# A change to a kernel

A Trainium2 kernel in raw Bass. Each change is traced through the code before it is run; then its result is given, and at the end why.

## The inputs

From the reference program:

~~~python
D_MODEL = 1024
BATCH = 1
SEQ = 256
DEPTH = 2
N_MIXERS = 3
BLOCK = 128
RMS_EPS = 1e-6
SWA_HEADS = 16
SWA_KV_HEADS = 2
SWA_HEAD_DIM = 64
SWA_WINDOW = 128
REL_BUCKETS = 32
REL_MAX_DIST = 128
SB_HEADS = 16
SB_HEAD_DIM = 64
MLA_HEADS = 16
MLA_NOPE_DIM = 64
MLA_ROPE_DIM = 32
MLA_V_DIM = 64
MLA_Q_RANK = 384
MLA_KV_RANK = 256
ROPE_THETA = 10000.0
FFN_DIM = 2816
N_EXPERTS = 8
TOP_K = 2
EXPERT_DIM = 3584
kernel_name = 'hybrid_swa_stickbreak_mla_moe_trunk'
_drawn_inputs = setup_inputs
def setup_inputs(seed: int = 0) -> dict:
    key = jax.random.key(seed)
    ks = jax.random.split(key, 24)
    f32 = jnp.float32
    nA, nB, nC = _n_layers_of(0), _n_layers_of(1), _n_layers_of(2)
    n_dense, n_moe = len(range(0, DEPTH, 2)), len(range(1, DEPTH, 2))
    def w(k, shape, fan_in):
        return jax.random.normal(k, shape, f32) * (fan_in ** -0.5)
    def gain(k, shape):
        return 1.0 + 0.02 * jax.random.normal(k, shape, f32)
    qkv_a = (SWA_HEADS + 2 * SWA_KV_HEADS) * SWA_HEAD_DIM
    mla_down = MLA_Q_RANK + MLA_KV_RANK + MLA_ROPE_DIM
    return {
        'x': jax.random.normal(ks[0], (BATCH, SEQ, D_MODEL), f32),
        'rel_bias': 0.5 * jax.random.normal(ks[1], (REL_BUCKETS, SWA_HEADS), f32),
        'attn_norm': gain(ks[2], (DEPTH, D_MODEL)),
        'ffn_norm': gain(ks[3], (DEPTH, D_MODEL)),
        'final_norm': gain(ks[4], (D_MODEL,)),
        'swa_w_qkv': w(ks[5], (nA, D_MODEL, qkv_a), D_MODEL),
        'swa_b_qkv': 0.02 * jax.random.normal(ks[6], (nA, qkv_a), f32),
        'swa_sinks': 0.5 * jax.random.normal(ks[7], (nA, SWA_HEADS), f32),
        'swa_w_o': w(ks[8], (nA, SWA_HEADS * SWA_HEAD_DIM, D_MODEL), SWA_HEADS * SWA_HEAD_DIM),
        'sb_w_qkv': w(ks[9], (nB, D_MODEL, 3 * SB_HEADS * SB_HEAD_DIM), D_MODEL),
        'sb_w_o': w(ks[10], (nB, SB_HEADS * SB_HEAD_DIM, D_MODEL), SB_HEADS * SB_HEAD_DIM),
        'mla_w_down': w(ks[11], (nC, D_MODEL, mla_down), D_MODEL),
        'mla_q_norm': gain(ks[12], (nC, MLA_Q_RANK)),
        'mla_w_uq': w(ks[13], (nC, MLA_Q_RANK, MLA_HEADS * (MLA_NOPE_DIM + MLA_ROPE_DIM)), MLA_Q_RANK),
        'mla_kv_norm': gain(ks[14], (nC, MLA_KV_RANK)),
        'mla_w_ukv': w(ks[15], (nC, MLA_KV_RANK, MLA_HEADS * (MLA_NOPE_DIM + MLA_V_DIM)), MLA_KV_RANK),
        'mla_w_o': w(ks[16], (nC, MLA_HEADS * MLA_V_DIM, D_MODEL), MLA_HEADS * MLA_V_DIM),
        'ffn_w_gate': w(ks[17], (n_dense, D_MODEL, FFN_DIM), D_MODEL),
        'ffn_w_up': w(ks[18], (n_dense, D_MODEL, FFN_DIM), D_MODEL),
        'ffn_w_down': w(ks[19], (n_dense, FFN_DIM, D_MODEL), FFN_DIM),
        'moe_router': w(ks[20], (n_moe, D_MODEL, N_EXPERTS), D_MODEL),
        'moe_w_gate': w(ks[21], (n_moe, N_EXPERTS, D_MODEL, EXPERT_DIM), D_MODEL),
        'moe_w_up': w(ks[22], (n_moe, N_EXPERTS, D_MODEL, EXPERT_DIM), D_MODEL),
        'moe_w_down': w(ks[23], (n_moe, N_EXPERTS, EXPERT_DIM, D_MODEL), EXPERT_DIM),
    }
def setup_inputs(seed=0):
    import zlib
    import numpy as np
    out = dict(_drawn_inputs(seed))
    spreads = {}
    factors = {'final_norm': 2.872, 'swa_sinks': 5.349}
    for name, (base, spread) in spreads.items():
        noise = np.random.default_rng([zlib.crc32(name.encode()), seed]).standard_normal(out[name].shape)
        drawn = base * np.exp(spread * noise) if base else spread * noise
        out[name] = __import__('jax').numpy.asarray(drawn.astype(out[name].dtype))
    for name, factor in factors.items():
        out[name] = (out[name] * factor).astype(out[name].dtype)
    return out
~~~

## The kernel

This version passes the check below. Parts that the changes do not touch are left out, as marked.

~~~python
from contextlib import ExitStack
import numpy as np
import concourse.bass as bass
from concourse import mybir
F32 = mybir.dt.float32
F32R = mybir.dt.float32r
I32 = mybir.dt.int32
ALU = mybir.AluOpType
ACT = mybir.ActivationFunctionType
AX = mybir.AxisListType
P = 128
SEQ, D = 256, 1024
TB = SEQ // P
DT = D // P
HALF = 512
DH = D // HALF
H, HD = 16, 64
FT = H * HD // P
KV = 2
WINDOW = 128
GROUP = 4
# ... lines 22 to 24 left out
E, EDIM = 8, 3584
BLOCKS = EDIM // HALF
BT = HALF // P
CAP = P
PASSES = -(-SEQ // CAP)
# ... lines 30 to 32 left out
SOFT_TOP = 30.0
NORM_ORDER = [(tb, dh) for dh in range(DH) for tb in range(TB)]
HALF_T = DT // 2
RAW = 7
SPLIT = 3
FFN_BLOCKS = -(-FFN_TILES // BT)
# ... lines 39 to 43 left out
def unit_ends():
    ends, at = [], {}
    def add(name, *keys):
# ... lines 47 to 53 stand in the diff
            add(("ffn", kind, b), *([("fy", DH - 1, TB - 1)] if short else [None, None]))
        else:
# ... lines 56 to 63 stand in the diff
            add(("moe", kind, b), None, ("y", DH - 1) if b == BLOCKS - 1 else None)
# ... lines 65 to 67 left out
ENDS, AT = unit_ends()
N_MOE = AT["moe"]
MOE_UNITS = len(ENDS) - N_MOE
# ... lines 71 to 73 left out
def end(name):
    n = AT[name]
    later = [v for v in list(AT.values()) + [len(ENDS)] if v > n]
    return min(later) - 1
# ... lines 78 to 98 left out
class Uses:
    def __init__(self):
        self.at, self.fills, self.frees, self.next = {}, [0] * 8, [0] * 8, 0
    def use(self, key, bank=None, counted=True):
        if bank is None:
            bank = self.next
            self.next = (bank + 1) % 8
# ... lines 106 to 111 stand in the diff
    def transposed(name):
# ... lines 113 to 116 left out
    for j in range(FT // 2):
        u.use(("q", j))
        if j == 1:
            for n in range(4):
# ... lines 121 to 139 stand in the diff
            u.use(("fg", b, c), c)
            u.use(("fu", b, c), 2 + c)
    for tb in range(TB):
        for dh in range(DH):
            u.use(("fy", dh, tb), 4 + 2 * tb + dh)
    transposed("hT2")
    for j in range(FT // 2):
# ... lines 147 to 156 stand in the diff
        u.use(("oT1", n), 6 + n % 2)
    for dh in range(DH):
        for tb in range(TB):
            u.use(("wo1", dh, tb))
# ... lines 161 to 168 stand in the diff
        u.use(("u", b), 2 + b % 2)
        if b == 0:
            u.use("gates", 7)
        else:
            u.use(("hidT", b - 1), 6 + (b - 1) % 2)
# ... lines 174 to 188 stand in the diff
    def __init__(self, engine, sem):
        self.engine, self.sem, self.n, self.i, self.each = engine, sem, 0, None, 0
    def mark(self, instruction):
        instruction.then_inc(self.sem, 1)
        self.n += 1
    def settle(self):
        self.engine.wait_ge(self.sem, self.n if self.i is None else self.i * self.each + self.n)
    def loop(self, i, each):
        self.i, self.each, self.start = i, each, self.n
    def end(self):
        assert self.n - self.start == self.each, (self.n - self.start, self.each)
def build(nc, a):
    ctx = ExitStack()
    with ctx:
        def sb(name, shape, dt=F32):
            return ctx.enter_context(nc.sbuf_tensor(name, shape, dt))
        def sem(name):
            return ctx.enter_context(nc.semaphore(name))
        raw = [sb(f"raw{n}", [P, HALF_T, HALF]) for n in range(RAW)]
# ... lines 208 to 216 left out
        hid_high = sb("hid_high", [P, 2 * HALF], F32R)
        hid_low = sb("hid_low", [P, 2 * HALF], F32R)
# ... lines 219 to 247 left out
        crowd = sb("crowd", [P, 8])
        posm = sb("posm", [P, TB, E])
        comb = sb("comb", [P, TB, E])
        pcol = sb("pcol", [P, TB, 1])
        ccol = sb("ccol", [P, TB, 1])
        n_items = sb("n_items", [P, 1], I32)
        ident = consts[:, C_IDENT:C_IDENT + P]
        tri = consts[:, C_TRI:C_TRI + P]
        before = consts[:, C_BEFORE:C_BEFORE + P]
# ... lines 257 to 271 left out
        soft = [work[:, n * 768:(n + 1) * 768].rearrange("p (a k) -> p a k", a=2) for n in range(2)]
        fail = [work[:, (2 + n) * 768:(3 + n) * 768].rearrange("p (a k) -> p a k", a=2) for n in range(2)]
        stick = [work[:, (4 + n) * 768:(5 + n) * 768].rearrange("p (a k) -> p a k", a=2) for n in range(2)]
# ... lines 275 to 286 left out
        gates = work[0:CAP, w0:w0 + SEQ]
        y_sb = qT[0:CAP, 0:D // SEQ, :].rearrange("p t s -> p (t s)")
        bank = ctx.enter_context(nc.psum_tensor("bank", [P, 8, HALF], F32))
# ... lines 290 to 321 left out
        z_ready = sem("z_ready")
        clamped_ready = sem("clamped_ready")
        soft_ready = sem("soft_ready")
        fail_ready = sem("fail_ready")
        stick_used = sem("stick_used")
        masks_ready = sem("masks_ready")
        gap_ready = sem("gap_ready")
        gap_exp = sem("gap_exp")
# ... lines 330 to 336 stand in the diff
        trunk_done = sem("trunk_done")
# ... lines 338 to 342 left out
        def begin(pe, key, i=None):
            b, _, n = USES[key]
            if looped(key):
                pe.wait_ge(psum_free[b], i * FREES[b] + n)
            elif n > 0:
                pe.wait_ge(psum_free[b], n)
            return bank[:, b, :]
        def filled(ins, key):
            ins.then_inc(psum_full[USES[key][0]], 1)
        def full(eng, key, i=None):
            b, n, _ = USES[key]
            eng.wait_ge(psum_full[b], i * FILLS[b] + (n + 1) if looped(key) else n + 1)
            return bank[:, b, :]
        def freed(ins, key):
            ins.then_inc(psum_free[USES[key][0]], 1)
        def taken(eng, key, i=None):
            b, _, n = USES[key]
            eng.wait_ge(psum_free[b], i * FREES[b] + (n + 1) if looped(key) else n + 1)
        def used(eng, n, i=None):
            key = ENDS[n]
            if key is not None:
                full(eng, key, i)
            elif n < N_MOE:
                eng.wait_ge(units_used, COUNTED[n])
            else:
                eng.wait_ge(units_used, i * MOE_COUNTED + COUNTED[n])
# ... lines 369 to 371 left out
        for kind in ("gate", "up"):
            for n in range(2):
                narrow[AT[("ffn", kind, FFN_BLOCKS - 1)] + n] = FFN - (FFN_BLOCKS - 1) * HALF
        def make_high(act, n, i=None):
# ... lines 376 to 387 stand in the diff
            dve.wait_ge(high_done, through(n, i))
            c = narrow.get(n, HALF)
            nc.vector.tensor_tensor(low[n % SPLIT][:, :, 0:c], raw[n % RAW][:, :, 0:c],
                                    high[n % SPLIT][:, :, 0:c].bitcast(F32), ALU.subtract).then_inc(low_done, 1)
# ... lines 392 to 395 left out
        def _(sp):
            for tb in range(TB):
                sp.dma_start(x[:, tb, :], a["x"][0, tb * P:(tb + 1) * P, :]).then_inc(x_loaded[tb], 16)
            sp.dma_start(gain_row[:, :], a["attn_norm"][0:1].to_broadcast([P, D])).then_inc(gain_loaded, 16)
            def load(n, dst, src, i=None):
                if i is not None or n >= RAW:
                    sp.wait_ge(low_done, through(n - RAW, i))
                sp.dma_start(dst, src).then_inc(raw_full[n % RAW], 16)
            def columns(n, w, c0, c1, i=None):
                for k in range(2):
# ... lines 406 to 411 stand in the diff
                    load(n + k, by_rows(raw[(n + k) % RAW]), w[lo:lo + 2 * P, :].rearrange("(t p) n -> p t n", p=P), i)
            w = a["swa_w_qkv"][0]
            for n in range(3):
                columns(AT["qkv0"] + 2 * n, w, n * HALF, min((n + 1) * HALF, w.shape[1]))
                if n == 0:
                    sp.dma_start(bias_tiles[:, :], a["swa_b_qkv"][0, 0:(H + KV) * HD].rearrange("(t p) -> t p", p=P)).then_inc(biases_loaded, 16)
# ... lines 418 to 432 stand in the diff
                    whole = a["moe_w_" + kind][0]
# ... lines 434 to 439 left out
            sp.wait_ge(items_ready, 1)
# ... lines 441 to 462 left out
        def _(act):
            def load_gain(k):
                row = [None, a["ffn_norm"][0:1], a["attn_norm"][1:2], a["ffn_norm"][1:2],
                       a["final_norm"].rearrange("(o d) -> o d", o=1)][k]
                act.wait_ge(h_ready, TB * DH * k)
# ... lines 468 to 473 left out
            def split_to(n):
                while highs[0] <= n:
                    make_high(act, highs[0])
                    highs[0] += 1
# ... lines 478 to 495 left out
            def input_part_high(name, j):
                b = full(act, (name, j))
                nc.scalar.copy(inT_high[:, 2 * j:2 * j + 2, :].rearrange("p t s -> p (t s)"), b).then_inc(input_high_ready, 1)
# ... lines 499 to 510 left out
            act.dma_start(hankel.rearrange("p (h k) -> p h k", h=H),
                          bass.AP(bias_dram, 1, [[1, P], [2 * WINDOW, H], [1, WINDOW]])).then_inc(hankel_loaded, 16)
# ... lines 513 to 521 left out
            for g in range(H // GROUP + 3):
                if g < H // GROUP:
                    s, m = score[g % 3], g % 3
                    act.wait_ge(max_ready, g + 1)
                    for n in range(GROUP):
                        for tb, c0, c1 in ((1, 0, 2 * P), (0, 2 * P, 3 * P)):
                            nc.scalar.activation(s[:, n, c0:c1], s[:, n, c0:c1], ACT.Exp,
                                                 bias=shift[:, m, tb, n:n + 1],
                                                 accum_out=row_sum[:, m, tb, n:n + 1])
                    nc.scalar.activation(sink_exp[:, m, :, :], sink_gap[:, m, :, :], ACT.Exp).then_inc(exp_done, 1)
                if g >= 3:
                    input_part_high("oT0", g - 3)
                if 2 <= g < H // GROUP + 2:
# ... lines 535 to 540 stand in the diff
            input_high("hT1")
            load_gain(2)
            def ffn_high(b):
                cols = 2 * HALF if b < FFN_BLOCKS - 1 else HALF
# ... lines 545 to 548 left out
                nc.scalar.copy(hid_high[:, 0:cols], f_prod[:, 0:cols]).then_inc(f_high_ready, 1)
# ... lines 550 to 564 left out
            for j in range(FT // 2):
# ... lines 566 to 600 stand in the diff
                b = full(act, (name, q), i)
                nc.scalar.copy(gathered_high[:, 4 * q:4 * q + 4, :],
                               b.rearrange("p (t s) -> p t s", t=4)).then_inc(gathered_high_ready, 1)
            def item(i, last):
# ... lines 605 to 611 stand in the diff
                        make_high(act, N_MOE + done, i)
# ... lines 613 to 621 left out
                    elif kind == "down" and b == BLOCKS - 2:
                        hidden_high(BLOCKS - 1)
                        if not last:
                            for q in range(2):
                                gathered_part("gather", q, i)
# ... lines 627 to 632 stand in the diff
            items = act.value_load(n_items[0:1, 0:1], min_val=E, max_val=PASSES * E)
# ... lines 634 to 644 left out
        def _(dve):
# ... lines 646 to 648 left out
            def split_to(n):
                while lows[0] <= n:
                    make_low(dve, lows[0])
                    lows[0] += 1
            def add_to_x(key, tb, dh, i=None):
                b = full(dve, key, i)
                part = x[:, tb, dh * HALF:(dh + 1) * HALF]
                ins = V.tensor_tensor(part, part, b, ALU.add)
                freed(ins, key)
                return ins
            def norm(k, name=None, units=()):
                def inverse_root(tb, sums):
# ... lines 661 to 663 left out
                    V.tensor_scalar(meansq[:, tb:tb + 1], meansq[:, tb:tb + 1], 1.0 / D, EPS, ALU.mult,
                                    ALU.add).then_inc(meansq_ready, 1)
# ... lines 666 to 727 left out
            V.tensor_scalar(mask_scale[:, :], ident, -MASKED, None, ALU.mult).then_inc(masks_ready, 1)
# ... lines 729 to 731 left out
            for g in range(H // GROUP + 3):
                if g < H // GROUP:
# ... lines 734 to 752 left out
                    V.tensor_tensor(sink_gap[:, m, :, :], shift[:, m, :, :], ms, ALU.subtract).then_inc(max_ready, 1)
                if 1 <= g <= H // GROUP:
# ... lines 755 to 760 left out
                    for tb, c0, c1 in ((1, 0, 2 * P), (0, 2 * P, 3 * P)):
                        inv = inverse[:, m, tb, :].unsqueeze(2).to_broadcast([P, GROUP, c1 - c0])
# ... lines 763 to 770 stand in the diff
                cols = 2 * HALF if b < FFN_BLOCKS - 1 else HALF
                dve.wait_ge(f_high_ready, b + 1)
                V.tensor_tensor(hid_low[:, 0:cols], f_prod[:, 0:cols], hid_high[:, 0:cols].bitcast(F32),
                                ALU.subtract).then_inc(f_low_ready, 1)
# ... lines 775 to 790 left out
            for j in range(FT // 2):
                split_to(AT["q1"] + j // 2 * 2 + SPLIT)
                b = full(dve, ("q1", j))
# ... lines 794 to 826 stand in the diff
            def wide(v):
                return v.unsqueeze(2).to_broadcast([P, TB, E])
            dsc = desc.unsqueeze(1).to_broadcast([P, TB, E])
            R = [route[:, n, :, :] for n in range(12)]
            K = [picks[:, n, :] for n in range(12)]
# ... lines 832 to 842 left out
            link(V.scalar_tensor_tensor(R[3], R[1], -3e38, logits, ALU.mult, ALU.add))
# ... lines 844 to 881 stand in the diff
                    freed(V.tensor_tensor(hid_low[:, 0:HALF], bank[:, USES[("hidT", b)][0], :],
                                          hid_high[:, 0:HALF].bitcast(F32), ALU.subtract), ("hidT", b))
                for tb in range(TB):
# ... lines 885 to 891 stand in the diff
                        make_low(dve, N_MOE + done, i)
# ... lines 893 to 895 left out
                    elif kind == "up":
# ... lines 897 to 899 left out
                        if b == 0 and not last:
                            dve.wait_ge(weighted_ready, i + 1)
# ... lines 902 to 915 stand in the diff
            items = dve.value_load(n_items[0:1, 0:1], min_val=E, max_val=PASSES * E)
# ... lines 917 to 921 left out
            V.memset(crowd[:, 0:1], 0.0).then_inc(trunk_done, 1)
            dve.wait_ge(final_sumsq, TB)
            V.tensor_scalar(meansq[:, :], sumsq[:, :, 0], 1.0 / D, EPS, ALU.mult, ALU.add).then_inc(final_meansq, 1)
            dve.wait_ge(final_root, 1)
            dve.wait_ge(gain_loaded, 16 * 5)
            V.reciprocal(rstd[:, :], root[:, :]).then_inc(final_rstd, 1)
            dve.wait_ge(final_rstd, 1)
            for tb in range(TB):
                V.scalar_tensor_tensor(h[:, tb, :], x[:, tb, :], rstd[:, tb:tb + 1], gain_row[:, :],
                                       ALU.mult, ALU.mult).then_inc(result_ready, 1)
        @block.tensor
        def _(pe):
# ... lines 934 to 941 left out
            def product(out, left, right, start, stop, **kw):
                mm(out, left[0], right[0], start, False, **kw)
                mm(out, left[0], right[1], False, False, **kw)
                return mm(out, left[1], right[0], False, stop, **kw)
# ... lines 946 to 965 left out
            def transposed_h(k):
                transposed(h, f"hT{k}", lambda n: pe.wait_ge(h_ready, TB * DH * k + n))
                arriving.extend((f"hT{k}", j) for j in range(4))
            def from_heads(k):
                arriving.extend((f"oT{k}", j) for j in range(4))
# ... lines 971 to 980 stand in the diff
                            b = begin(pe, key) if k == 0 else bank[:, USES[key][0], :]
                            for t in range(HALF_T):
                                ins = product(b, inputs(HALF_T * k + t, tokens(tb)), (w[0][:, t, :], w[1][:, t, :]),
                                              k == 0 and t == 0, k == 1 and t == HALF_T - 1)
# ... lines 985 to 990 stand in the diff
                    for j, key in enumerate(keys):
                        b = begin(pe, key) if k == 0 else bank[:, USES[key][0], :]
                        for s in range(2):
                            for t in range(HALF_T):
                                cols = slice((2 * j + s) * P, (2 * j + s + 1) * P)
# ... lines 996 to 1036 left out
            def swa_scores(g):
                kv = g * GROUP // (H // KV)
                taken(pe, ("q", g))
                for half in range(2):
                    p0 = half * HD
                    for kind, tb, n in (("s1", 1, 2 * P), ("s0", 0, P)):
                        b = begin(pe, (kind, g, half))
                        for j in range(2):
                            ins = mm(b[:, j * n:(j + 1) * n], qT[p0:p0 + HD, 2 * g + j, tb * P:(tb + 1) * P],
                                     kT_swa[p0:p0 + HD, kv, 0:n], True, True)
                        filled(ins, (kind, g, half))
            def swa_transpose(g):
                s = score[g % 3].rearrange("p a k -> p (a k)")
                pe.wait_ge(probs_ready, g + 1)
                for t in range(3):
                    b = begin(pe, ("pT", g, t))
                    for c in range(4):
                        ins = nc.tensor.transpose(b[:, c * P:(c + 1) * P], s[:, (4 * t + c) * P:(4 * t + c + 1) * P], ident)
                    filled(ins, ("pT", g, t))
            def swa_values(g):
                kv = g * GROUP // (H // KV)
                for t in range(3):
                    taken(pe, ("pT", g, t))
                b = begin(pe, ("oT0", g)).rearrange("p (j s) -> p j s", j=2)
                for half in range(2):
                    for tb, parts in ((0, ((2, 0),)), (1, ((0, 0), (1, 1)))):
                        for c, kb in parts:
                            ins = mm(b[half * HD:(half + 1) * HD, :, tb * P:(tb + 1) * P],
                                     v_swa[:, kb, kv * HD:(kv + 1) * HD], probT[:, 2 * half:2 * half + 2, c, :],
                                     c == parts[0][0], c == parts[-1][0])
# ... lines 1067 to 1081 stand in the diff
                pe.wait_ge(f_low_ready, b + 1)
                for k in range(end(("ffn", "down", b)) - n0 + 1):
                    w = unit(n0 + k)
                    wh, wl = by_rows(w[0]), by_rows(w[1])
                    for tb in range(TB):
                        for s in range(2):
                            for dh in range(DH):
                                key = ("fy", dh, tb)
                                first = b == 0 and k == 0 and s == 0
                                last = b == FFN_BLOCKS - 1 and s == 1
# ... lines 1092 to 1105 left out
            transposed_h(2)
# ... lines 1107 to 1113 stand in the diff
                for half in range(2):
                    p0 = half * HD
                    b = begin(pe, ("z", n, half))
                    mm(b[:, 0:SEQ], kT[p0:p0 + HD, n, 0:P], qT[p0:p0 + HD, n, :], True, False, skip_group_check=True)
                    mm(b[:, SEQ:SEQ + P], kT[p0:p0 + HD, n, P:SEQ], qT[p0:p0 + HD, n, P:SEQ], False, False,
                       skip_group_check=True)
                    for c in (0, SEQ):
                        ins = mm(b[:, c:c + P], mask_scale[:, :], mask_tri[:, :], False, False, skip_group_check=True)
                ins.then_inc(z_ready, 1)
            def sb_sums(n):
                pe.wait_ge(fail_ready, n + 1)
# ... lines 1125 to 1131 left out
            def sb_values(n):
# ... lines 1133 to 1148 left out
                    filled(ins, key)
# ... lines 1150 to 1159 stand in the diff
            from_heads(1)
# ... lines 1161 to 1186 left out
            def gate_or_up(kind, b, i):
                n0, key = AT[("moe", kind, b)], (kind[0], b)
# ... lines 1189 to 1194 stand in the diff
                                      (w[0][:, t, :], w[1][:, t, :]), tt == 0, tt == DT - 1)
# ... lines 1196 to 1205 left out
            def expert_down(b, i):
                n0 = AT[("moe", "down", b)]
                taken(pe, ("hidT", b), i)
# ... lines 1209 to 1229 stand in the diff
                    elif b < BLOCKS - 1:
# ... lines 1231 to 1239 left out
                    elif kind == "down" and b == BLOCKS - 2:
                        transposed_hidden(BLOCKS - 1, i)
                        if not last:
                            pe.wait_ge(place_ready, i + 2)
# ... lines 1244 to 1255 stand in the diff
            pe.wait_ge(place_ready, 1)
            gather("first gather")
            pe.wait_ge(items_ready, 1)
# ... lines 1259 to 1277 left out
~~~

## The check

Each version is built for the chip and then run in the instruction-level simulator with its race detector on. The run must end, and the outputs must be finite and agree with the reference within bounds. A version can fail by a data race, a semaphore race, a deadlock, NaN or inf, wrong values, a read of memory that it has not written, or a refusal by the build. The simulator fills memory that was never written with NaN and refuses most reads of bytes that still belong to an earlier tile. The race detector takes semaphore waits and drains, with what follows from them, as order. Queue order serves between TensorE's matmuls and transposes, except in the row-tile case below; on another engine it does not order a compute instruction's write after an earlier compute instruction's read, whatever the distance. It also counts as data races, when nothing orders them, two engines on one PSUM bank and 32-partition quadrant, reads included; two matmuls from different row tiles of one tiling mode into one bank and quadrant; and two Pool instructions in which different Q7 cores both read or both write the same 16 partitions, the cores being counted from each operand's start partition. A wait on an engine's compute instruction covers its earlier compute instructions. Most reads of SBUF or PSUM bytes last written under another tensor's name are refused, padding included.

## Change 1, to the kernel above

~~~diff
--- before.py
+++ after.py
@@ -47,7 +47,7 @@
         at[name] = len(ends)
         ends.extend(keys)
     add("qkv0", None, ("q", 1), None, ("q", 3), None, "v")
-    add("wo0", None, ("wo0", 0, TB - 1), None, ("wo0", 1, TB - 1))
+    add("wo0", None, None, ("wo0", 0, TB - 1), ("wo0", 1, TB - 1))
     for kind, b in block_order(FFN_BLOCKS):
         short = b == FFN_BLOCKS - 1
         if kind == "down":
@@ -56,8 +56,8 @@
             add(("ffn", kind, b), None, ("f" + kind[0], b, 0 if short else 1))
     add("q1", None, ("q1", 1), None, ("q1", 3))
     add("k1", None, ("k1", 1), None, ("k1", 3))
-    add("v1", None, ("v1", 0, TB - 1), None, ("v1", 1, TB - 1))
-    add("wo1", None, ("wo1", 0, TB - 1), None, ("wo1", 1, TB - 1))
+    add("v1", None, None, ("v1", 0, TB - 1), ("v1", 1, TB - 1))
+    add("wo1", None, None, ("wo1", 0, TB - 1), ("wo1", 1, TB - 1))
     at["moe"] = len(ends)
     for kind, b in block_order(BLOCKS):
         if kind == "down":
@@ -106,6 +106,12 @@
         self.at[key] = (bank, self.fills[bank], self.frees[bank])
         self.fills[bank] += 1
         self.frees[bank] += counted
+LAST = H // GROUP - 1
+SWA_STEPS = ([("scores", 0), ("scores", 1)]
+             + [s for g in range(LAST - 1) for s in
+                ([("scores", g + 2), ("transpose", g)] + ([("values", g - 1)] if g else []))]
+             + [("transpose", LAST - 1), ("values", LAST - 2), ("project", 0), ("values", LAST - 1),
+                ("transpose", LAST), ("project", 1), ("values", LAST)])
 def plan():
     u = Uses()
     u.use("bias rows")
@@ -121,19 +127,19 @@
                 u.use(("toeplitz", n))
     u.use("k")
     u.use("v")
-    for g in range(H // GROUP + 3):
-        if g < H // GROUP:
+    for step, g in SWA_STEPS:
+        if step == "scores":
             for half in range(2):
                 u.use(("s1", g, half))
                 u.use(("s0", g, half))
-        if 2 <= g < H // GROUP + 2:
+        elif step == "transpose":
             for t in range(3):
-                u.use(("pT", g - 2, t))
-        if g >= 3:
-            u.use(("oT0", g - 3))
-    for dh in range(DH):
-        for tb in range(TB):
-            u.use(("wo0", dh, tb))
+                u.use(("pT", g, t))
+        elif step == "values":
+            u.use(("oT0", g), u.at[("oT0", g - 1)][0] if g == H // GROUP - 1 else None)
+        else:
+            for tb in range(TB):
+                u.use(("wo0", g, tb))
     transposed("hT1")
     for b in range(FFN_BLOCKS):
         for c in range(2 if b < FFN_BLOCKS - 1 else 1):
@@ -147,10 +153,11 @@
         u.use(("q1", j))
     for j in range(FT // 2):
         u.use(("k1", j))
-    for vh in range(2):
-        for tb in range(TB):
-            u.use(("v1", vh, tb))
     for b in range(FT):
+        if b == 2:
+            for vh in range(2):
+                for tb in range(TB):
+                    u.use(("v1", vh, tb), 4 + 2 * vh + tb)
         for half in range(2):
             u.use(("z", b, half), (2 * b + half) % 6)
     for n in range(FT // 2):
@@ -161,8 +168,8 @@
     transposed("hT3")
     u.use("logits")
     u.use("places")
-    u.use(("first gather", 0), 7, counted=False)
-    u.use(("first gather", 1), 6, counted=False)
+    u.use(("first gather", 0), 1, counted=False)
+    u.use(("first gather", 1), 3, counted=False)
     fills, frees = list(u.fills), list(u.frees)
     for b in range(BLOCKS):
         u.use(("g", b), b % 2)
@@ -174,15 +181,13 @@
     u.use(("hidT", BLOCKS - 1), 6 + (BLOCKS - 1) % 2)
     for dh in range(DH):
         u.use(("y", dh), 4 + dh)
-    u.use(("gather", 0), 7, counted=False)
-    u.use(("gather", 1), 6, counted=False)
+    u.use(("gather", 0), 1, counted=False)
+    u.use(("gather", 1), 3, counted=False)
     for n in range(TB * DH):
         u.use(("scatter", n), 7 - n % 2)
-        b, full, free = u.at[("scatter", n)]
-        u.at[("last scatter", n)] = (b, full - 1, free)
     return u.at, [b - a for a, b in zip(fills, u.fills)], [b - a for a, b in zip(frees, u.frees)]
 USES, FILLS, FREES = plan()
-IN_LOOP = {"g", "u", "y", "gates", "gather", "scatter", "last scatter", "hidT"}
+IN_LOOP = {"g", "u", "y", "gates", "gather", "scatter", "hidT"}
 def looped(key):
     return (key if isinstance(key, str) else key[0]) in IN_LOOP
 class Steps:
@@ -330,7 +335,7 @@
         picks_ready = sem("picks_ready")
         items_ready = sem("items_ready")
         place_ready = sem("place_ready")
-        gathered_ready = sem("gathered_ready")
+        gathered_ready = [sem(f"gathered_ready{q}") for q in range(2)]
         weighted_ready = sem("weighted_ready")
         act_steps = sem("act_steps")
         dve_steps = sem("dve_steps")
@@ -376,12 +381,8 @@
             r = n % RAW
             value = 16 * (n // RAW + 1)
             act.wait_ge(raw_full[r], value if i is None else i * (16 * MOE_UNITS // RAW) + value)
-            if n - SPLIT >= N_MOE:
+            if n >= SPLIT:
                 used(act, n - SPLIT, i)
-            elif i is not None and not isinstance(i, int):
-                used(act, n - SPLIT + MOE_UNITS, i - 1)
-            elif n >= SPLIT:
-                used(act, n - SPLIT)
             c = narrow.get(n, HALF)
             nc.scalar.copy(high[n % SPLIT][:, :, 0:c], raw[r][:, :, 0:c]).then_inc(high_done, 1)
         def make_low(dve, n, i=None):
@@ -406,6 +407,12 @@
                     r0 = k * HALF_T * P
                     load(n + k, raw[(n + k) % RAW][:, :, 0:c1 - c0],
                          w[r0:r0 + HALF_T * P, c0:c1].rearrange("(t p) n -> p t n", p=P), i)
+            def quarters(n, w, c0):
+                for k in range(2):
+                    for dh in range(DH):
+                        m, r0, lo = n + DH * k + dh, k * HALF_T * P, c0 + dh * HALF
+                        load(m, raw[m % RAW][:, :, :],
+                             w[r0:r0 + HALF_T * P, lo:lo + HALF].rearrange("(t p) n -> p t n", p=P))
             def rows(n, w, r0, r1, i=None):
                 for k in range((r1 - r0) // (2 * P)):
                     lo = r0 + 2 * k * P
@@ -418,15 +425,14 @@
                     sp.dma_start(v_bias[:, :], a["swa_b_qkv"][:, (H + KV) * HD:]).then_inc(small_loaded, 16)
                     sp.dma_start(sinks[:, :], a["swa_sinks"].to_broadcast([P, H])).then_inc(small_loaded, 16)
                     sp.dma_start(router[:, :, :], a["moe_router"][0].rearrange("(t p) e -> p t e", p=P)).then_inc(small_loaded, 16)
-            for dh in range(DH):
-                columns(AT["wo0"] + 2 * dh, a["swa_w_o"][0], dh * HALF, (dh + 1) * HALF)
+            quarters(AT["wo0"], a["swa_w_o"][0], 0)
             for kind, b in block_order(FFN_BLOCKS):
                 lo, hi = b * HALF, min((b + 1) * HALF, FFN)
                 (rows if kind == "down" else columns)(AT[("ffn", kind, b)], a["ffn_w_" + kind][0], lo, hi)
-            for n in range(6):
+            for n in range(4):
                 columns(AT["q1"] + 2 * n, a["sb_w_qkv"][0], n * HALF, (n + 1) * HALF)
-            for dh in range(DH):
-                columns(AT["wo1"] + 2 * dh, a["sb_w_o"][0], dh * HALF, (dh + 1) * HALF)
+            quarters(AT["v1"], a["sb_w_qkv"][0], 2 * D)
+            quarters(AT["wo1"], a["sb_w_o"][0], 0)
             def expert_loads(e, i):
                 for kind, b in block_order(BLOCKS):
                     lo, hi = b * HALF, (b + 1) * HALF
@@ -535,6 +541,8 @@
                     for t in range(3):
                         b = full(act, ("pT", g - 2, t))
                         freed(nc.scalar.copy(probs[:, t * HALF:(t + 1) * HALF], b), ("pT", g - 2, t))
+                if g == H // GROUP + 1:
+                    split_to(AT["wo0"] + SPLIT)
             split_to(end("wo0") + SPLIT - 1)
             norm(1, "wo0")
             split_to(end("wo0") + SPLIT)
@@ -566,35 +574,39 @@
                 split_to(AT["k1"] + j // 2 * 2 + SPLIT)
                 b = full(act, ("k1", j))
                 freed(nc.scalar.copy(kT[:, 2 * j:2 * j + 2, :].rearrange("p t s -> p (t s)"), b), ("k1", j))
+            nc.scalar.preload_act_table_set("natural_log_exp_and_others")
+            def log_one_plus_exp(b):
+                act.wait_ge(clamped_ready, b + 1)
+                steps.mark(nc.scalar.activation(soft[b % 2], soft[b % 2], ACT.Exp))
+                steps.settle()
+                nc.scalar.activation(soft[b % 2], soft[b % 2], ACT.Ln, bias=1.0).then_inc(soft_ready, 1)
+            log_one_plus_exp(0)
+            split_to(end("k1") + SPLIT)
+            log_one_plus_exp(1)
             split_to(end("v1") + SPLIT - 1)
-            nc.scalar.preload_act_table_set("natural_log_exp_and_others")
-            for b in range(FT + 1):
-                if b < FT:
-                    act.wait_ge(clamped_ready, b + 1)
-                    steps.mark(nc.scalar.activation(soft[b % 2], soft[b % 2], ACT.Exp))
-                    steps.settle()
-                    nc.scalar.activation(soft[b % 2], soft[b % 2], ACT.Ln, bias=1.0).then_inc(soft_ready, 1)
-                if b == 1:
+            for c in range(FT):
+                if c >= 1 and c + 1 < FT:
+                    log_one_plus_exp(c + 1)
+                if c == 4:
                     split_to(end("v1") + SPLIT)
-                if b >= 1:
-                    c = b - 1
-                    if c >= 2 and c % 2 == 0:
-                        act.wait_ge(stick_used, c // 2)
-                    elif c >= 2:
-                        full(act, ("oT1", c // 2 - 1))
-                    for half in range(2):
-                        p = full(act, ("z", c, half))
-                        freed(nc.scalar.activation(stick[c % 2][:, half, :], p[:, 0:3 * P], ACT.Exp), ("z", c, half))
-                if b >= 4 and b % 2 == 0:
-                    input_part_high("oT1", b // 2 - 2)
+                if c >= 2 and c % 2 == 0:
+                    act.wait_ge(stick_used, c // 2)
+                elif c >= 2:
+                    full(act, ("oT1", c // 2 - 1))
+                for half in range(2):
+                    p = full(act, ("z", c, half))
+                    freed(nc.scalar.activation(stick[c % 2][:, half, :], p[:, 0:3 * P], ACT.Exp), ("z", c, half))
+                if c >= 3 and c % 2 == 1:
+                    input_part_high("oT1", c // 2 - 1)
             input_part_high("oT1", FT // 2 - 1)
             split_to(end("wo1") + SPLIT - 1)
             norm(3, "wo1")
             for j in (1, 3):
                 b = full(act, ("hT3", j))
                 freed(nc.scalar.copy(routed[:, 2 * j:2 * j + 2, :].rearrange("p t s -> p (t s)"), b), ("hT3", j))
+            nc.scalar.preload_act_table(ACT.Exp)
+            split_to(N_MOE + SPLIT - 1)
             load_gain(4)
-            used(act, N_MOE - 1)
             act.wait_ge(gap_ready, 1)
             nc.scalar.activation(picks[:, 5, :], picks[:, 4, :], ACT.Exp).then_inc(gap_exp, 1)
             def gathered_part(name, q, i=None):
@@ -605,7 +617,7 @@
                 def hidden_high(b):
                     p = full(act, ("hidT", b), i)
                     nc.scalar.copy(hid_high[:, 0:HALF], p).then_inc(input_high_ready, 1)
-                done = SPLIT - 1
+                done = SPLIT
                 for kind, b in block_order(BLOCKS):
                     n = end(("moe", kind, b)) - N_MOE
                     while done < min(n + SPLIT, MOE_UNITS if last else n + SPLIT):
@@ -627,6 +639,8 @@
                 for dh in range(DH):
                     p = full(act, ("y", dh), i)
                     freed(nc.scalar.copy(y_sb[:, dh * HALF:(dh + 1) * HALF], p[0:CAP, :]), ("y", dh))
+                if not last:
+                    make_high(act, N_MOE + MOE_UNITS + SPLIT - 1, i)
             for q in range(2):
                 gathered_part("first gather", q)
             act.wait_ge(items_ready, 1)
@@ -763,8 +777,10 @@
                         ins = V.tensor_tensor(s[:, :, c0:c1], s[:, :, c0:c1], inv, ALU.mult)
                     ins.then_inc(probs_ready, 1)
                 if g >= 3:
+                    if g == H // GROUP + 2:
+                        split_to(AT["wo0"] + SPLIT)
                     input_part_low("oT0", g - 3)
-            norm(1, "wo0", [AT["wo0"] + 2 * dh + SPLIT for dh in range(DH)])
+            norm(1, "wo0", [AT["wo0"] + dh + 1 + SPLIT for dh in range(DH)])
             split_to(end("wo0") + SPLIT)
             input_low("hT1")
             def ffn_low(b):
@@ -794,33 +810,42 @@
                 freed(V.tensor_scalar(qT[:, 2 * j:2 * j + 2, :].rearrange("p t s -> p (t s)"), b, SCALE, None,
                                       ALU.mult), ("q1", j))
             split_to(end("k1") + SPLIT - 1)
+            def clamp(b):
+                lo = 2 * b % 6
+                dve.wait_ge(z_ready, b + 1)
+                V.tensor_scalar(soft[b % 2], bank[:, lo:lo + 2, 0:3 * P], SOFT_TOP, None, ALU.min).then_inc(clamped_ready, 1)
+            def soft_plus(b):
+                lo = 2 * b % 6
+                dve.wait_ge(soft_ready, b + 1)
+                if b >= 2:
+                    for half in range(2):
+                        full(dve, ("z", b - 2, half))
+                V.tensor_tensor(fail[b % 2], bank[:, lo:lo + 2, 0:3 * P], soft[b % 2], ALU.max).then_inc(fail_ready, 1)
+            clamp(0)
+            clamp(1)
+            split_to(end("k1") + SPLIT)
+            soft_plus(0)
+            soft_plus(1)
             for vh in range(2):
-                split_to(AT["v1"] + 2 * vh + SPLIT)
+                split_to(AT["v1"] + vh + 1 + SPLIT)
                 for tb in range(TB):
                     b = full(dve, ("v1", vh, tb))
                     freed(V.tensor_copy(v_sb[:, tb, vh * HALF:(vh + 1) * HALF], b), ("v1", vh, tb))
-            for b in range(FT + 1):
-                if b == 2:
+            for b in range(2, FT + 1):
+                if b >= 3:
+                    soft_plus(b - 1)
+                if b < FT:
+                    clamp(b)
+                if b == 4:
                     split_to(end("v1") + SPLIT)
-                if 1 <= b <= FT:
-                    c = b - 1
-                    lo = 2 * c % 6
-                    dve.wait_ge(soft_ready, b)
-                    if c >= 2:
-                        for half in range(2):
-                            full(dve, ("z", c - 2, half))
-                    V.tensor_tensor(fail[c % 2], bank[:, lo:lo + 2, 0:3 * P], soft[c % 2], ALU.max).then_inc(fail_ready, 1)
-                if b < FT:
-                    lo = 2 * b % 6
-                    dve.wait_ge(z_ready, b + 1)
-                    V.tensor_scalar(soft[b % 2], bank[:, lo:lo + 2, 0:3 * P], SOFT_TOP, None, ALU.min).then_inc(clamped_ready, 1)
                 if b >= 4 and b % 2 == 0:
                     input_part_low("oT1", b // 2 - 2)
             input_part_low("oT1", FT // 2 - 1)
-            norm(3, "wo1", [AT["wo1"] + 2 * dh + SPLIT for dh in range(DH)])
+            norm(3, "wo1", [AT["wo1"] + dh + 1 + SPLIT for dh in range(DH)])
             for j in (0, 2):
                 b = full(dve, ("hT3", j))
                 freed(V.tensor_copy(routed[:, 2 * j:2 * j + 2, :].rearrange("p t s -> p (t s)"), b), ("hT3", j))
+            split_to(N_MOE + SPLIT - 1)
             def link(ins):
                 steps.mark(ins)
                 steps.settle()
@@ -844,38 +869,25 @@
             largest(R[3], K[2], R[4], (R[5], K[3]))
             V.tensor_tensor(K[4], K[2], K[0], ALU.subtract).then_inc(gap_ready, 1)
             V.tensor_tensor(R[6], R[1], R[4], ALU.add).then_inc(picks_ready, 1)
-            dve.wait_ge(gap_exp, 1)
-            link(V.tensor_scalar(K[6], K[5], 1.0, None, ALU.add))
-            link(V.reciprocal(K[7], K[6]))
-            link(V.tensor_tensor(K[8], K[5], K[7], ALU.mult))
-            link(V.tensor_tensor(R[7], R[1], wide(K[7]), ALU.mult))
-            link(V.tensor_tensor(R[8], R[4], wide(K[8]), ALU.mult))
-            link(V.tensor_tensor(comb[:, :, :], R[7], R[8], ALU.add))
             b = full(dve, "places")
             link(V.scalar_tensor_tensor(R[9], b[:, 0:TB * E].rearrange("p (t e) -> p t e", t=TB), 1.0, R[6],
                                         ALU.add, ALU.mult))
             link(V.tensor_scalar(posm[:, :, :], R[9], -1.0, None, ALU.add))
-            ins = V.tensor_reduce(crowd[:, 0:1], b[:, TB * E:(TB + 1) * E], axis=AX.X, op=ALU.max)
-            freed(ins, "places")
-            taken(dve, "places")
-            for n in range(1, PASSES):
-                V.tensor_scalar(crowd[:, n:n + 1], crowd[:, 0:1], float(n * CAP), float(E), ALU.is_gt, ALU.mult)
-            link(V.memset(crowd[:, PASSES:PASSES + 1], float(E)))
-            link(V.tensor_reduce(crowd[:, PASSES + 1:PASSES + 2], crowd[:, 1:PASSES + 1], axis=AX.X, op=ALU.add))
-            V.tensor_copy(n_items[:, :], crowd[:, PASSES + 1:PASSES + 2]).then_inc(items_ready, 1)
             def choose(e):
                 steps.mark(V.tensor_copy(pcol[:, :, :], posm[:, :, e]))
-                steps.mark(V.tensor_copy(ccol[:, :, :], comb[:, :, e]))
                 steps.settle()
                 for tb in range(TB):
                     ins = V.tensor_scalar(place[:, tb, :], iota, pcol[:, tb, :], None, ALU.is_equal)
                 ins.then_inc(place_ready, 1)
+            def choose_weights(e):
+                steps.mark(V.tensor_copy(ccol[:, :, :], comb[:, :, e]))
+                steps.settle()
             def gathered_part(name, q, value):
                 dve.wait_ge(gathered_high_ready, value)
                 part = slice(4 * q, 4 * q + 4)
                 b = bank[:, USES[(name, q)][0], :].rearrange("p (t s) -> p t s", t=4)
                 V.tensor_tensor(gathered_low[:, part, :], b, gathered_high[:, part, :].bitcast(F32),
-                                ALU.subtract).then_inc(gathered_ready, 1)
+                                ALU.subtract).then_inc(gathered_ready[q], 1)
             def item(i, last):
                 def hidden_low(b):
                     dve.wait_ge(input_high_ready, i * BLOCKS + (inputs[0] + b + 1))
@@ -885,7 +897,7 @@
                     ins = V.tensor_scalar(weighted[:, tb, :], iota, pcol[:, tb, :], ccol[:, tb, :],
                                           ALU.is_equal, ALU.mult)
                 ins.then_inc(weighted_ready, 1)
-                done = SPLIT - 1
+                done = SPLIT
                 for kind, b in block_order(BLOCKS):
                     n = end(("moe", kind, b)) - N_MOE
                     while done < min(n + SPLIT, MOE_UNITS if last else n + SPLIT):
@@ -902,14 +914,33 @@
                             here = posm[:, :, bass.ds(i & (E - 1), 1)]
                             steps.mark(V.tensor_scalar(here, here, -float(CAP), None, ALU.add))
                             choose(bass.ds((i + 1) & (E - 1), 1))
+                            choose_weights(bass.ds((i + 1) & (E - 1), 1))
                     elif kind == "down" and b == BLOCKS - 2:
                         hidden_low(BLOCKS - 1)
                         if not last:
                             for q in range(2):
                                 gathered_part("gather", q, i * 2 + (q + 3))
+                if not last:
+                    make_low(dve, N_MOE + MOE_UNITS + SPLIT - 1, i)
                 for n in range(TB * DH):
-                    add_to_x(("last scatter" if last else "scatter", n), n // DH, n % DH, i)
+                    add_to_x(("scatter", n), n % TB, n // TB, i)
             choose(slice(0, 1))
+            ins = V.tensor_reduce(crowd[:, 0:1], b[:, TB * E:(TB + 1) * E], axis=AX.X, op=ALU.max)
+            freed(ins, "places")
+            taken(dve, "places")
+            for n in range(1, PASSES):
+                V.tensor_scalar(crowd[:, n:n + 1], crowd[:, 0:1], float(n * CAP), float(E), ALU.is_gt, ALU.mult)
+            link(V.memset(crowd[:, PASSES:PASSES + 1], float(E)))
+            link(V.tensor_reduce(crowd[:, PASSES + 1:PASSES + 2], crowd[:, 1:PASSES + 1], axis=AX.X, op=ALU.add))
+            V.tensor_copy(n_items[:, :], crowd[:, PASSES + 1:PASSES + 2]).then_inc(items_ready, 1)
+            dve.wait_ge(gap_exp, 1)
+            link(V.tensor_scalar(K[6], K[5], 1.0, None, ALU.add))
+            link(V.reciprocal(K[7], K[6]))
+            link(V.tensor_tensor(K[8], K[5], K[7], ALU.mult))
+            link(V.tensor_tensor(R[7], R[1], wide(K[7]), ALU.mult))
+            link(V.tensor_tensor(R[8], R[4], wide(K[8]), ALU.mult))
+            link(V.tensor_tensor(comb[:, :, :], R[7], R[8], ALU.add))
+            choose_weights(slice(0, 1))
             for q in range(2):
                 gathered_part("first gather", q, q + 1)
             dve.wait_ge(items_ready, 1)
@@ -971,10 +1002,10 @@
             every = slice(0, SEQ)
             def tokens(tb):
                 return slice(tb * P, (tb + 1) * P)
-            def by_tokens(name, n0):
-                for dh in range(DH):
-                    for k in range(2):
-                        n = n0 + 2 * dh + k
+            def by_tokens(name, n0, between=(None,) * 4):
+                for k in range(2):
+                    for dh in range(DH):
+                        n = n0 + DH * k + dh
                         w = unit(n)
                         for tb in range(TB):
                             key = (name, dh, tb)
@@ -985,6 +1016,8 @@
                             if k == 1:
                                 filled(ins, key)
                         used_up(ins, n)
+                        if between[n - n0] is not None:
+                            between[n - n0]()
             def by_features(keys, n0):
                 for k in range(2):
                     w = unit(n0 + k)
@@ -1067,15 +1100,15 @@
                 filled(ins, ("oT0", g))
             pe.wait_ge(k_swa_ready, 1)
             taken(pe, "v")
-            for g in range(H // GROUP + 3):
-                if g < H // GROUP:
-                    swa_scores(g)
-                if 2 <= g < H // GROUP + 2:
-                    swa_transpose(g - 2)
-                if g >= 3:
-                    swa_values(g - 3)
+            swa = {"scores": swa_scores, "transpose": swa_transpose, "values": swa_values}
+            projects = [n for n, (step, _) in enumerate(SWA_STEPS) if step == "project"]
+            def swa_steps(first, last):
+                for step, g in SWA_STEPS[first:last]:
+                    swa[step](g)
+            swa_steps(0, projects[0])
             from_heads(0)
-            by_tokens("wo0", AT["wo0"])
+            by_tokens("wo0", AT["wo0"], (lambda: swa_steps(projects[0] + 1, projects[1]),
+                                         lambda: swa_steps(projects[1] + 1, len(SWA_STEPS)), None, None))
             transposed_h(1)
             def ffn_down(b):
                 n0 = AT[("ffn", "down", b)]
@@ -1107,7 +1140,6 @@
             for name in ("q1", "k1"):
                 for n in range(2):
                     by_features([(name, 2 * n), (name, 2 * n + 1)], AT[name] + 2 * n)
-            by_tokens("v1", AT["v1"])
             def sb_scores(n):
                 taken(pe, ("q1", n // 2))
                 taken(pe, ("k1", n // 2))
@@ -1150,10 +1182,13 @@
                 else:
                     ins.then_inc(stick_used, 1)
             pe.wait_ge(masks_ready, 2)
-            for n in range(FT + 2):
-                if n < FT:
+            sb_scores(0)
+            sb_scores(1)
+            by_tokens("v1", AT["v1"])
+            for n in range(1, FT + 2):
+                if 2 <= n < FT:
                     sb_scores(n)
-                if 1 <= n <= FT:
+                if n <= FT:
                     sb_sums(n - 1)
                 if n >= 2:
                     sb_values(n - 2)
@@ -1189,6 +1224,8 @@
                 out = begin(pe, key, i)
                 for k in range(2):
                     w = unit(n0 + k, i)
+                    if kind == "gate" and b == 0:
+                        pe.wait_ge(gathered_ready[k], i + 1)
                     for t in range(HALF_T):
                         tt = HALF_T * k + t
                         ins = product(out[0:CAP, :], (gathered_high[:, tt, :], gathered_low[:, tt, :]),
@@ -1209,21 +1246,22 @@
                 for k in range(2):
                     w = unit(n0 + k, i)
                     wh, wl = by_rows(w[0]), by_rows(w[1])
-                    for s in range(2):
+                    steps = [(s, dh) for s in range(2) for dh in range(DH)]
+                    if b == BLOCKS - 1 and k == 1:
+                        steps = [(s, dh) for dh in range(DH) for s in range(2)]
+                    for s, dh in steps:
                         c = (2 * k + s) * CAP
-                        for dh in range(DH):
-                            key = ("y", dh)
-                            first = b == 0 and k == 0 and s == 0
-                            last = b == BLOCKS - 1 and k == 1 and s == 1
-                            out = begin(pe, key, i) if first else bank[:, USES[key][0], :]
-                            cols = slice(dh * HALF, (dh + 1) * HALF)
-                            ins = product(out[0:CAP, :], (hid_high[:, c:c + CAP], hid_low[:, c:c + CAP]),
-                                          (wh[:, s, cols], wl[:, s, cols]), first, last)
-                            if last:
-                                filled(ins, key)
+                        key = ("y", dh)
+                        first = b == 0 and k == 0 and s == 0
+                        last = b == BLOCKS - 1 and k == 1 and s == 1
+                        out = begin(pe, key, i) if first else bank[:, USES[key][0], :]
+                        cols = slice(dh * HALF, (dh + 1) * HALF)
+                        ins = product(out[0:CAP, :], (hid_high[:, c:c + CAP], hid_low[:, c:c + CAP]),
+                                      (wh[:, s, cols], wl[:, s, cols]), first, last)
+                        if last:
+                            filled(ins, key)
                     used_up(ins, n0 + k)
             def item(i, last):
-                pe.wait_ge(gathered_ready, i * 2 + 2)
                 for kind, b in block_order(BLOCKS):
                     if kind != "down":
                         gate_or_up(kind, b, i)
@@ -1244,12 +1282,13 @@
                             gather("gather", i)
                 expert_down(BLOCKS - 1, i)
                 if not last:
-                    pe.wait_ge(gathered_ready, i * 2 + 4)
+                    for q in range(2):
+                        pe.wait_ge(gathered_ready[q], i + 2)
                 taken(pe, "gates", i)
-                for dh in range(DH):
-                    taken(pe, ("y", dh), i)
                 for n in range(TB * DH):
-                    tb, dh = n // DH, n % DH
+                    dh, tb = n // TB, n % TB
+                    if tb == 0:
+                        taken(pe, ("y", dh), i)
                     out = begin(pe, ("scatter", n), i)
                     filled(mm(out, gates[:, tb * P:(tb + 1) * P], y_sb[:, dh * HALF:(dh + 1) * HALF], True, True),
                            ("scatter", n))
~~~

### Trace

1. Hunks in order.
 - `unit_ends`: `wo0`, `v1`, `wo1` units get two `None` ends, then two PSUM keys.
 - `SWA_STEPS` and `plan`: attention steps interleave with `wo0`; the last `oT0` takes its predecessor's bank; `v1` moves to banks 4 to 7 between z blocks 1 and 2; gathers move to banks 1 and 3; `last scatter` goes.
 - `gathered_ready` becomes two semaphores.
 - `make_high` loses its cross-item branch.
 - SP gets `quarters`.
 - ACT: an earlier `wo0` split, `log_one_plus_exp` run ahead of the exponentials, an Exp preload, `done = SPLIT`, and a `make_high` at the item's end.
 - DVE: matching splits, `clamp`/`soft_plus`, the router chain reordered, `choose_weights`, a `make_low` at the item's end, scatter order.
 - PE: `by_tokens` goes k-outer with `between`; two `sb_scores` precede `v1`; gather waits are split; the last down unit goes dh-outer; scatter goes dh-outer.

2. Unit order. `quarters` loads `m = n + DH * k + dh`, and `by_tokens` reads `n = n0 + DH * k + dh`. Unit 0 is (k0, dh0), 1 is (k0, dh1), 2 is (k1, dh0), 3 is (k1, dh1). `filled` comes at k = 1, so keys belong on units 2 and 3, which matches `None, None, (.,0,TB-1), (.,1,TB-1)`.

3. `SWA_STEPS` with LAST = 3: scores 0, 1, 2, transpose 0, scores 3, transpose 1, values 0, transpose 2, values 1, project 0, values 2, transpose 3, project 1, values 3. On PE, unit 0 is followed by values 2 and transpose 3, unit 1 by values 3. The plan's order is the same.
 Can an open `wo0` group be cleared by another step? With start bank s, project 0 holds s+3 and s+4, values 2 s+5, transpose 3 s+6, s+7 and s, project 1 s+1 and s+2. Values 3 is put on s+5 explicitly. All differ from the four open banks, so this closes.

4. Splits around `wo0`. ACT at g = 5 has `split_to(AT["wo0"] + SPLIT)`, high wo0+3, which needs unit 0 used. Unit 0 precedes values 2 and transpose 3, both already consumed by ACT in that trip. DVE makes the low at g = 6, before `input_part_low("oT0", 3)`. PE needs it only for unit 3. No cycle.

5. z and `v1` banks. z0 has banks 0 and 1, z1 has 2 and 3, `v1` has 4 to 7, z2 has 4 and 5. PE runs `sb_scores(0)`, `sb_scores(1)`, `v1`, then scores 2 at n = 2. The order agrees with the plan.
 May `clamp(2)` overwrite `soft[0]` while `soft_plus(0)` reads it, given that DVE queue order gives no write-after-read order? `clamp(2)` waits `z_ready` 3. PE issues that score after `sb_sums(0)`, which has waited `fail_ready` 1, the increment of `soft_plus(0)`. Closed through PE.

6. First trips of the stick-breaking stretch. DVE does `clamp(0)`, `clamp(1)` (`clamped_ready` 2). ACT does log 0, `split_to(end("k1") + SPLIT)` (high v1+2), log 1, then `split_to(end("v1") + SPLIT - 1)`. Here `end("v1")` is v1+3, so ACT stops at v1+5, which is wo1+1.
 DVE lows reach v1+2 before `soft_plus(0)`, then v1+4 and v1+5 in the `vh` loop. High v1+5 needs unit v1+2, whose own low v1+2 is made without it. This stretch advances.

7. Middle trips, in which both engines make unit v1+6. ACT runs:
 `if c >= 1 and c + 1 < FT: log_one_plus_exp(c + 1)` and then `if c == 4: split_to(end("v1") + SPLIT)`.
 DVE runs, at trip b: `soft_plus(b - 1)`, `clamp(b)`, then `if b == 4: split_to(end("v1") + SPLIT)`.
 ACT c = 1 takes log 2, c = 2 log 3, c = 3 log 4, c = 4 log 5. DVE b = 2 does clamp 2, b = 3 clamp 3, b = 4 clamp 4. After clamp 4, `clamped_ready` is 5.

8. Does DVE's split at b = 4 wait on something that ACT can reach? `lows[0]` is v1+6, so `make_low` runs with `dve.wait_ge(high_done, through(n, i))` for unit v1+6. The body of `through` is left out, but its use for buffer reuse makes it the count that includes that unit.
 ACT makes high v1+6 only at c = 4, because every earlier `split_to` printed stopped at v1+5. Before that line ACT must finish `log_one_plus_exp(5)`, which begins `act.wait_ge(clamped_ready, b + 1)` with value 6. The sixth increment is `clamp(5)`, which stands in DVE trip b = 5, behind the split.

9. Can anything else release either side? The only printed `clamped_ready` increment is in `clamp`, and `high_done` is incremented in `make_high`, which ACT alone issues. DVE is an in-order queue: the Trainium skill's PSUM page states that the VectorE and ScalarE queues are strict FIFO, so neither engine passes its blocked wait.
 PE can issue scores 5 at n = 5 (`z_ready` 6), but `sb_sums(4)` then waits `fail_ready` 5 from `soft_plus(4)`, also in DVE trip b = 5. PE stops too.
 Do the engines get this far? ACT c = 3 needs `clamped_ready` 5, which clamp 4 gives. `soft_plus(3)` needs `soft_ready` 4, given by ACT c = 2. `input_part_high("oT1", 0)` at c = 3 needs values 1, which PE issues at n = 3. All are met, so the cycle is reached.

10. The old loop for comparison: ACT split at b = 1 after log 1, which needs only clamp 1, and DVE split at b = 2 before clamp 2. There the highs came without a later clamp. The new placement puts ACT's split one log further than DVE's clamps have gone.

11. Expert part. Per item, `done` runs from SPLIT to MOE_UNITS+SPLIT-2, and the added call makes MOE_UNITS+SPLIT-1: 42 units. Seven raw buffers get 6 loads each, and 42 is divisible by 3, so slots repeat. `used` for the extra unit is index N_MOE+41, `("y", 1)`, which exists. `split_to(N_MOE + SPLIT - 1)` supplies the first three units. The counts close.

12. Gather waits: each `gathered_ready[q]` gains one per item; PE waits `i + 1` before half k and `i + 2` before scatter. `gathered_part` is called once per q. Scatter 0 and 1 are dh 0 on both engines (`n % TB`, `n // TB` against `dh, tb = n // TB, n % TB`). These close. Whether `preload_act_table` is accepted cannot be seen on the page.

13. Weighing. The fault in steps 7 to 9 does not depend on timing: DVE at b = 4 waits for high v1+6, ACT at c = 4 waits for clamp 5 before making it, and clamp 5 follows DVE's wait. The earlier stretches traced close without a race. The forecast is that the run stops in the stick-breaking layer with ACT, DVE and PE waiting on each other.

Verdict before the run: it deadlocks (chance of passing: 3 in 100).

### Result

The version deadlocked.

~~~text
DeadlockException: Deadlock detected!
simulate(): machine quiescent with 33 timeline(s) still parked — deadlock:
  core 0 I-1208: parked on SemWait { wait: SyncWait { sync_type: semaphore, id: 153, ant_name: Some("clamped_ready"), wait_mode: sem_ge_imm, wait_value: Some(6), wait_reg: None }, receive_overhead_ns: 8 }
  core 0 I-2256: parked on SemWait { wait: SyncWait { sync_type: semaphore, id: 107, ant_name: Some("high_done"), wait_mode: sem_ge_imm, wait_value: Some(60), wait_reg: None }, receive_overhead_ns: 7 }
  core 0 I-5612: parked on SemWait { wait: SyncWait { sync_type: semaphore, id: 155, ant_name: Some("fail_ready"), wait_mode: sem_ge_imm, wait_value: Some(5), wait_reg: None }, receive_overhead_ns: 29 }
[cut]
~~~

## Trying a fix

Steps 7 to 9 found this fault. `clamped_ready` 6 is ACT's log 5, `high_done` 60 is DVE's wait for unit index 59, which is v1+6 with `AT["v1"]` at 53, and `fail_ready` 5 is PE's `sb_sums(4)`. ACT must make that unit's high before log 5; the message is cut.

~~~diff
--- before.py
+++ after.py
@@ -588,5 +588,5 @@
                 if c >= 1 and c + 1 < FT:
                     log_one_plus_exp(c + 1)
-                if c == 4:
+                if c == 3:
                     split_to(end("v1") + SPLIT)
                 if c >= 2 and c % 2 == 0:
~~~

At c = 3 ACT needs only `clamp(4)`, which precedes DVE's split, and the high then needs the already scheduled `v1` unit 3. DVE can make its low and go on to `soft_plus(4)` and `clamp(5)`, which also releases PE. Counts, buffers and banks stay as they were. The `wo0` and `wo1` splits show no such inversion. The remaining risk is a later fault in the reordered router or expert part that the deadlock hid. Chance of passing: 84 in 100.

The patched version passed the check.

The pass confirms that the first cycle is gone and shows no later fault in this check; the patched version was not run on a chip. It cures the fault without a new wait and keeps the rest of the change; ACT's high now stands one trip earlier, ahead of the exponentials of `c == 3`. "ACT must make that unit's high before log 5" is too strong: by the printed lines, DVE's split at `b == 5`, after `clamp(5)`, would also do.

## Why change 1 failed

The rule is in the code: each engine runs its queue in order, so a wait holds back every increment written behind it. Where one engine waits for a unit that another makes, the maker must reach it without needing, directly or through a third engine, what the waiting engine does after that wait. The waiting engine may come later: DVE may need what ACT does after its high.

Before the change that held: ACT split after log 1 and DVE ahead of `clamp(2)`, so the high needed no clamp behind DVE's wait.

The Trainium skill's PSUM page states that ScalarE and VectorE queues are strict FIFO, so a chip would hang on the same waits (not run).

The trace in hindsight. The forecast of a deadlock was right, and steps 7 to 9 decided it. The `wo0` banks, the v1+5 limit and the 42 expert units hold on a recount.

Step 8 rested on the left-out body of `through`; the awaited `high_done` count is one more than the unit's index, which bears out that reading. Step 11's 42 follows from `BLOCKS` = 7 with three kinds of two units each; the body of `block_order` is left out. Step 12 left open whether `preload_act_table` is accepted; the patched version built and ran, which settles that the build accepts it.

To carry over. When a change moves a shared unit's split on two in-order engines, list the waits that each completes before the split. Check that the split which makes the awaited half, here ACT's high, does not stand behind a wait that is met, directly or through a third engine, only after the other engine's wait for that half.
